# Hybrid layers with bidirectional gated linear attention, windowed attention and SSD scan

A Trainium2 kernel in Tile, and a series of changes to it. Each change is traced through the code, then its result is given.

Each layer runs gated linear attention over groups of 128-token tiles, then windowed softmax attention, an SSD scan and a gated output projection, for the sample tiles and one prompt tile `CT`. Most scratch memory is one SBUF tile `work`, which `PLAN` and `START` cut into named views per phase; `sb` deals the views of a tag in rotation, so a view is reused with no check that its data has been read. Since these views lie in one tile, dependencies are found from overlapping bytes, and conflicting accesses keep the order in which the code traces them. Python generators advanced by `step` and `run` set that order, so that projections, score matmuls and value matmuls of neighbouring tiles interleave. The tensor engine accumulates in PSUM tiles tagged `d`, `m` and `s`, and the vector, scalar and GPSIMD engines do the elementwise work.

## The inputs

The reference program's inputs, by name, type and shape:

~~~text
x_prompt: float32 [1, 128, 1024]
x_sample: float32 [1, 2048, 1024]
c: float32 [1, 1024]
cache_k: float32 [1, 2, 128, 2, 64]
cache_v: float32 [1, 2, 128, 2, 64]
state_ssd: float32 [1, 2, 2, 8, 64, 128]
state_gla: float32 [1, 2, 2, 4, 32, 64]
c_ctx: float32 [1024]
w_ada: float32 [2, 1024, 3072]
b_ada: float32 [2, 3072]
norm_w: float32 [2, 1024]
w_in: float32 [2, 1024, 3120]
conv_w: float32 [2, 5, 1024]
conv_b: float32 [2, 1024]
ssd_a_log: float32 [2, 2, 8]
ssd_dt_bias: float32 [2, 2, 8]
ssd_d: float32 [2, 8]
ssd_norm_w: float32 [2, 512]
gla_gk_up: float32 [2, 2, 16, 128]
gla_gk_b: float32 [2, 2, 128]
gla_norm_w: float32 [2, 64]
attn_q_norm: float32 [2, 64]
attn_k_norm: float32 [2, 64]
attn_sink: float32 [2, 4]
w_out: float32 [2, 1024, 1024]
~~~

## The kernel

This version passes the check below. Parts that the changes do not touch are left out, as marked.

~~~python
import math
from contextlib import ExitStack
import numpy as np
import concourse.bass as bass
import concourse.tile as tile
from concourse import mybir
from concourse._compat import with_exitstack
F32 = mybir.dt.float32
F16 = mybir.dt.float16
BF16 = mybir.dt.bfloat16
I32 = mybir.dt.int32
AF = mybir.ActivationFunctionType
ALU = mybir.AluOpType
AX = mybir.AxisListType
PSUM = bass.MemoryType.PSUM
DRAM = bass.MemoryType.DRAM
P = 128
DM = 1024
KB = DM // P
GRID_W = 64
EPS = 1e-6
C_ID, C_TF, C_TB, C_GM, C_LO, C_OH, C_END = 0, 128, 256, 384, 512, 640, 656
def host_constants(nt):
    p = np.arange(P)
    row = p[:, None]
    ident = np.eye(P, dtype=np.float32)
    tri_f = (row <= p[None, :]).astype(np.float32)
    tri_b = (row >= p[None, :]).astype(np.float32)
    low = (row > p[None, :]).astype(np.float32)
    s, q = (p % 64)[:, None], np.arange(64)[None, :]
    gm = np.concatenate([s <= q, s >= q], axis=1).astype(np.float32)
    oh = ((row < 48) | ((row >= 64) & (row < 112))) & (row % 16 == np.arange(16)[None, :])
    base = np.concatenate([ident, tri_f, tri_b, gm, low, oh.astype(np.float32)], axis=1)
    inv = (np.float32(10000.0) ** (-np.arange(16, dtype=np.float32) / np.float32(16))).astype(np.float32)
    tok = np.arange(nt * P)
    pos = np.stack([tok // GRID_W, tok % GRID_W], axis=1).astype(np.float32)
    ang = pos[:, :, None] * inv[None, None, :]
    cos, sin = np.cos(ang).astype(np.float32), np.sin(ang).astype(np.float32)
    cos = np.stack([cos, cos], axis=2).reshape(nt, P, 64)
    sin = np.stack([-sin, sin], axis=2).reshape(nt, P, 64)
    rope = np.stack([cos, sin], axis=2)
    rope = np.ascontiguousarray(rope.transpose(1, 0, 2, 3).reshape(P, nt * 128))
    return np.ascontiguousarray(base), rope
PLAN = {
    "A": [("ups", 256, 1), ("am", 512, 2), ("at", 512, 2), ("h32", 512, 2), ("xjunk", 512, 1), ("qk", 512, 2), ("gv", 512, 2),
          ("ge", 512, 3), ("gk", 512, 1), ("gc", 512, 1), ("gkd", 512, 1), ("gqi", 512, 2), ("gki", 512, 1), ("gkt", 512, 1),
          ("gst", 512, 1), ("goa", 256, 1), ("lrt", 256, 1)],
    "C": [("bd", 1024, 2), ("goi", 256, 2), ("gqc", 256, 2), ("gov", 256, 2), ("gsq", 256, 1), ("gth", 256, 1)],
    "R": [("sl", 2048, 2)],
    "T": [("pts0", 1024, 1), ("pts1", 1024, 1), ("pr", 512, 4), ("qkx", 384, 2), ("asq", 384, 1), ("aqt", 256, 2), ("akt", 128, 4),
          ("av", 128, 5), ("ath", 256, 2), ("aot", 256, 1), ("ay", 256, 1), ("rope", 128, 2), ("kc", 128, 1)],
    "D": [("dbias", 16, 1), ("dal", 16, 1), ("dx", 272, 1), ("du", 272, 1), ("dw1", 272, 1), ("dln", 272, 1), ("dlam", 272, 1),
          ("dda", 272, 1), ("dacs", 272, 1), ("dtot", 272, 1), ("dr", 272, 1)],
    "S": [("SS", 64 * 2 + 1024 + 17 * 96 + 48, 1), ("acc", 512, 6), ("cth", 256, 1), ("s0", 512, 1), ("sx_", 512, 2), ("sbt", 256, 2), ("sat", 64, 2),
          ("sm", 512, 3), ("sxw", 512, 2), ("ssb", 512, 1), ("sy", 512, 2), ("sjd", 128, 1), ("scd", 8, 2)],
    "O": [("gate", 1024, 1), ("ym", 1024, 2), ("xs", 1024, 3), ("yt", 1024, 1), ("otm", 512, 2), ("sz", 512, 2), ("oyo", 512, 1),
          ("osb", 512, 1), ("ct", 256, 2), ("zjunk", 256, 1), ("oh32", 512, 2), ("oxj", 512, 1)],
    "M": [("rows", 128, 1), ("mr", 512, 1), ("bada", 512, 1), ("cond", 16, 1), ("ce", 16, 1), ("md", 32, 1), ("g0", 16, 1), ("ab", 32, 1)],
}
START = {"A": 0, "T": 0, "C": 8320, "R": 8320, "S": 0, "D": 7168, "O": 0}
WORDS = 12992
SLOTS = 7
@with_exitstack
def hybrid_kernel(ctx, tc, a, o):
    nc = tc.nc
    V, S, G, T, D = nc.vector, nc.scalar, nc.gpsimd, nc.tensor, nc.sync
    NT = a["x_sample"].shape[1] // P
    CT = NT
    NTT = NT + 1
    L = a["w_in"].shape[0]
    GROUPS = [[t for t in (2 * g, 2 * g + 1) if t < NT] for g in range((NT + 1) // 2)] + [[CT]]
    NG = len(GROUPS)
    small = ctx.enter_context(tc.tile_pool(name="small", bufs=2))
    big = ctx.enter_context(tc.tile_pool(name="big", bufs=1))
    psp = ctx.enter_context(tc.tile_pool(name="ps", bufs=1, space=PSUM))
    drp = ctx.enter_context(tc.tile_pool(name="dr", bufs=1, space=DRAM))
    def view(x, shape, dt=F32):
        n = math.prod(shape[1:])
        if dt in (BF16, F16):
            x = x[0:shape[0], 0:(n + 1) // 2].bitcast(dt)[:, 0:n]
        else:
            x = x[0:shape[0], 0:n]
        if len(shape) == 3:
            x = x.rearrange("p (a b) -> p a b", a=shape[1])
        elif len(shape) == 4:
            x = x.rearrange("p (a b c) -> p a b c", a=shape[1], b=shape[2])
        elif len(shape) == 5:
            x = x.rearrange("p (a b c d) -> p a b c d", a=shape[1], b=shape[2], c=shape[3])
        return x
    work = big.tile([P, WORDS], F32, name="work")
    slots = [big.tile([P, 2048], F32, name=f"slot{i}") for i in range(SLOTS)]
    stage = big.tile([P, 2048], F32, name="stage")
    where, turn = {}, {}
    for ph, items in PLAN.items():
        off = START.get(ph, 0)
        for name, words, n in items:
            where[name] = (ph, off, words, n)
            off += words * n
        assert off <= (WORDS if ph != "M" else 2048), (ph, off)
    m_slot = [None]
    def rot(xs, key):
        turn[key] = turn.get(key, -1) + 1
        return xs[turn[key] % len(xs)]
    def sb(tag, shape, dt=F32):
        if tag not in where:
            return small.tile(shape, dt, tag=tag, name=tag)
        ph, off, words, n = where[tag]
        off += words * rot(range(n), tag)
        return view((m_slot[0] if ph == "M" else work)[:, off:off + words], shape, dt)
    def arena(x):
        used = [0]
        def take(shape, dt=F32):
            n = math.prod(shape[1:])
            w = (n + 1) // 2 if dt in (BF16, F16) else n
            used[0] += w
            assert used[0] <= x.shape[1], (used[0], x.shape)
            return view(x[:, used[0] - w:used[0]], shape, dt)
        return take
    def psum(shape=None, tag="m"):
        return psp.tile(shape or [P, 512], F32, tag=tag, name="p" + tag, bufs={"d": 2, "m": 2, "s": 4}[tag])
    K = arena(big.tile([P, C_END + 128 + 64 + 64 + 128 + 512 + 8 + 132 + L * 161 + 646 + 512 + 4 * NTT + 2 * 512 + NTT * 48 + 8 + 384], F32, name="K"))
    cb = K([P, C_END])
    D.dma_start(cb, a["const_base"])
    ident = cb[:, C_ID:C_ID + 128]
    tri_f = cb[:, C_TF:C_TF + 128]
    tri_b = cb[:, C_TB:C_TB + 128]
    gmask = cb[:, C_GM:C_GM + 128].bitcast(I32)
    lower = cb[:, C_LO:C_LO + 128].bitcast(I32)
    ident_b = K([P, P], BF16)
    V.tensor_copy(ident_b, ident)
    ones = K([P, P])
    V.memset(ones, 1.0)
    neg_half = K([P, 64])
    V.memset(neg_half, -0.5)
    amask = K([P, 2, P], BF16)
    V.tensor_scalar(amask[:, 0], tri_f, -1.0, 1e30, ALU.add, ALU.mult)
    V.tensor_scalar(amask[:, 1], tri_b, -1.0, 1e30, ALU.add, ALU.mult)
    rmask = K([P, 2, 256])
    V.memset(rmask, 1.0)
    V.memset(rmask[:, 0].rearrange("p (c s) -> p c s", s=64)[:, :, 0:1], 0.0)
# ... lines 141 to 152 left out
    def rsqrt(out, var):
        n = var.shape[1]
        G.tensor_tensor(out, var, neg_half[:, :n], ALU.pow)
    def pow2_scale(amax, tag):
        cl = sb(tag + "cl", [P, 1])
        V.tensor_scalar(cl, amax, 1e-30, None, ALU.max)
        pb = sb(tag + "pb", [P, 1], I32)
        V.tensor_scalar(pb, cl.bitcast(I32), 0x7F800000, None, ALU.bitwise_and)
        rb = sb(tag + "rb", [P, 1], I32)
        V.tensor_scalar(rb, pb, -1.0, float(254 << 23), ALU.mult, ALU.add)
        c = sb(tag + "c", [P, 1])
        ci = sb(tag + "ci", [P, 1])
        V.tensor_scalar(c, rb.bitcast(F32), 2.0 ** 14, None, ALU.mult)
        V.tensor_scalar(ci, pb.bitcast(F32), 2.0 ** -14, None, ALU.mult)
        return c, ci
    def all_max(src, tag):
        r = sb(tag + "am", [P, 1])
        G.partition_all_reduce(r, src, P, bass.bass_isa.ReduceOp.max)
        return r
    filled = [0]
    def load_w(src, l, ranges, name, dst=None, row_scale=None):
# ... lines 174 to 190 left out
        if row_scale is None:
            V.tensor_tensor(inv, ci, hinv[l], ALU.mult)
        else:
            V.tensor_copy(inv, ci)
        return dst, inv
    def load_in(l, *ranges, name, dst=None):
        return load_w(a["w_in"], l, ranges, name, dst)
    def prod(out, lhs, rhs):
        n = 0
        for k in range(KB):
            for i, j in ((0, 1), (0, 0), (1, 0)):
                T.matmul(out, lhsT=lhs(i, k), rhs=rhs(j, k), start=(n == 0), stop=(n == 3 * KB - 1))
                n += 1
    HC = NT * P + 6
    HT = big.tile([P, 2, KB, HC + P + 2], F16, name="HT")
    for c0, c1 in ((0, 2), (2 + NT * P, HC), (HC + P, HC + P + 2)):
        V.memset(HT[:, :, :, c0:c1], 0.0)
    def hcol(t):
        return HC if t == CT else 2 + t * P
    def hs(t):
        return lambda j, k: HT[:, j, k, hcol(t):hcol(t) + P]
    x1 = [drp.tile([P, DM], F32, name=f"x1_{t}") for t in range(NTT)]
    ymix = [drp.tile([P, 512], F32, name=f"ymix_{t}") for t in range(NTT)]
    yacc = [drp.tile([P, 512], F32, name=f"yacc_{t}") for t in range(NTT)]
    oacc = [drp.tile([P, 256], F32, name=f"oacc_{t}") for t in range(NTT)]
    sqin = [drp.tile([P, 2, P], F32, name=f"sqin_{t}") for t in range(NTT)]
    gst = drp.tile([P, 2, 2 * NT, 64], F32, name="gst")
    gen = drp.tile([P, 2, 2 * NT, 64], F32, name="gen")
    grow = [drp.tile([2, DM], F32, name=f"grow_{l}") for l in range(L)]
    sct = [drp.tile([P, 2, P], F32, name=f"sct_{t}") for t in range(NTT)]
    sstb = [drp.tile([P, 512], F32, name=f"sstb_{t}") for t in range(NTT)]
    def x_in(l, t):
        if l:
            return x1[t]
        return a["x_prompt"][0] if t == CT else a["x_sample"][0, t * P:(t + 1) * P, :]
    def x_out(l, t):
        if l < L - 1:
            return x1[t]
        return o["y_prompt"][0] if t == CT else o["y_sample"][0, t * P:(t + 1) * P, :]
    vec, gsc, ssh, hinv = {}, {}, {}, {}
    def modulation(l, home, bufs):
# ... lines 232 to 252 left out
        def part(jj):
            nj = 4 if jj == 0 else 2
            bada = sb("bada", [P, 512])
            mr = sb("mr", [P, 512])
# ... lines 257 to 298 left out
        def gate():
            m_slot[0] = home
            mr = part(1)
            for j in range(2):
                D.dma_start(grow[l][:, 512 * j:512 * j + 512], mr[32 * j:32 * j + 2])
        return gate
    def normalise(l, t, x, hname, jname):
        ci = 1 if t == CT else 0
        ss = sb("ss", [P, 1])
        junk = sb(jname, [P, DM], BF16)
# ... lines 309 to 324 left out
    NCH = 2 * NT
# ... lines 326 to 350 left out
    def gla_group(l, s, g):
        tiles = GROUPS[g]
        n = len(tiles)
        W = n * P
# ... lines 355 to 365 left out
        for i, t in enumerate(tiles):
# ... lines 367 to 371 left out
            V.tensor_scalar(lr[:, i, 0:32], pv[:, 272:304], s.idl, None, ALU.mult)
        yield
        plr = psum(None, "s")
        for i in range(n):
# ... lines 376 to 412 left out
        S.copy(kt[:, :n], pk[:, :n])
        stg = None if tiles[0] == CT else sb("gst", [P, 2, 2, 2, 64])
        for c in range(2):
            pst = psum([P, 2, 2, 64], "s")
# ... lines 417 to 422 left out
            if stg is None:
                for d in range(2):
                    S.copy(s.sx[:, d, c + (2 if d == 0 else 0)], pst[:, d, 0])
            else:
                S.copy(stg[:, :, :n, c], pst[:, :, :n])
        if stg is not None:
# ... lines 429 to 450 left out
    def gla_states(l, s):
        sl = [sb("sl", [P, NCH, 64]) for _ in range(2)]
        D.dma_start(sl[0][:, 0], a["state_gla"][0, l, 0].rearrange("h k v -> (h k) v"))
        D.dma_start(sl[1][:, NCH - 1], a["state_gla"][0, l, 1].rearrange("h k v -> (h k) v"))
        D.dma_start(sl[0][:, 1:NCH], gst[:, 0, 0:NCH - 1])
        D.dma_start(sl[1][:, 0:NCH - 1], gst[:, 1, 1:NCH])
        for c in range(NCH - 1):
            V.scalar_tensor_tensor(sl[0][:, c + 1], sl[0][:, c], s.dec[:, 0, c:c + 1], sl[0][:, c + 1], ALU.mult, ALU.add)
            e = NCH - 1 - c
            V.scalar_tensor_tensor(sl[1][:, e - 1], sl[1][:, e], s.dec[:, 1, e:e + 1], sl[1][:, e - 1], ALU.mult, ALU.add)
        for d in range(2):
            D.dma_start(gen[:, d], sl[d])
        d0 = 2 * CT
        V.scalar_tensor_tensor(s.sx[:, 0, 2], s.sx[:, 0, 1], s.dec[:, 0, d0:d0 + 1], s.sx[:, 0, 2], ALU.mult, ALU.add)
        V.scalar_tensor_tensor(s.sx[:, 1, 1], s.sx[:, 1, 2], s.dec[:, 1, d0 + 1:d0 + 2], s.sx[:, 1, 1], ALU.mult, ALU.add)
        V.scalar_tensor_tensor(s.sx[:, 0, 3], s.sx[:, 0, 2], s.dec[:, 0, 2 * CT + 1:2 * CT + 2], s.sx[:, 0, 3], ALU.mult, ALU.add)
        V.scalar_tensor_tensor(s.sx[:, 1, 0], s.sx[:, 1, 1], s.dec[:, 1, 2 * CT:2 * CT + 1], s.sx[:, 1, 0], ALU.mult, ALU.add)
        D.dma_start(o["new_state_gla"][0, l, 0].rearrange("h k v -> (h k) v"), s.sx[:, 0, 3])
        D.dma_start(o["new_state_gla"][0, l, 1].rearrange("h k v -> (h k) v"), s.sx[:, 1, 0])
    def gla_out_begin(l, s):
        s.wg, s.ig = load_in(l, (2064, 2320), name="wgg")
        s.igh = sb("ggh", [P, 1])
        V.tensor_scalar(s.igh, s.ig, 0.5, None, ALU.mult)
        s.bd = [sb("bd", [P, 2, 2, 256]) for i in range(2)]
        for x in s.bd:
            G.memset(x, 0.0)
    def gla_out(l, s, t):
        bd = rot(s.bd, "sbd")
        oi = sb("goi", [P, 256])
        D.dma_start(oi, oacc[t])
        qi = sb("gqc", [P, 2, P])
        D.dma_start(qi, sqin[t])
        for hh in range(4):
            hp = slice(32 * hh, 32 * hh + 32)
            if t == CT:
                S.copy(bd[hp, :, :, 64 * hh:64 * hh + 64], s.sx[hp, :, 1:3, :])
            else:
                D.dma_start(bd[hp, :, :, 64 * hh:64 * hh + 64], gen[hp, :, 2 * t:2 * t + 2, :])
        po = psum()
        for c in range(2):
            cs = slice(64 * c, 64 * c + 64)
            for d in range(2):
                T.matmul(po[cs, 0:256], lhsT=qi[:, d, cs], rhs=bd[:, d, c], start=(d == 0), stop=(d == 1))
        ov = sb("gov", [P, 4, 64])
        ovf = ov.rearrange("p h d -> p (h d)")
        V.tensor_tensor(ovf, po[:, 0:256], oi, ALU.add)
        sq = sb("gsq", [P, 4, 64])
        S.activation(sq, ov, AF.Square)
        var = sb("gvar", [P, 4])
        V.tensor_reduce(var, sq, AX.X, ALU.add)
        V.tensor_scalar(var, var, 1.0 / 64, EPS, ALU.mult, ALU.add)
        rs = sb("grs", [P, 4])
        rsqrt(rs, var)
        V.tensor_scalar(rs, rs, s.igh, None, ALU.mult)
        pgg = psum(None, "d")
        prod(pgg[:, 0:256], hs(t), lambda j, k: s.wg[:, j, k, :])
        th = sb("gth", [P, 256])
        S.activation(th, pgg[:, 0:256], AF.Tanh, scale=s.igh)
        V.scalar_tensor_tensor(th, th, 1.0, pgg[:, 0:256], ALU.add, ALU.mult)
        G.tensor_tensor(ov, ov, rs.unsqueeze(2).to_broadcast([P, 4, 64]), ALU.mult)
        G.tensor_tensor(ovf, ovf, th, ALU.mult)
        D.dma_start(ymix[t][:, 0:256], ovf)
    class Att:
        pass
    def att_begin(l):
        s = Att()
        s.igh, s.nw, s.sink, s.vc, s.kct = k_att
        s.wq, s.iq = load_in(l, (2352, 2608), name="waq")
        s.wkv, s.ikv = load_in(l, (2608, 2864), name="wakv")
        s.wg, ig = load_in(l, (2864, 3120), name="wag")
        V.tensor_scalar(s.igh, ig, 0.5, None, ALU.mult)
        for hh in range(6):
            src = a["attn_q_norm"] if hh < 4 else a["attn_k_norm"]
            D.dma_start(s.nw[:, hh], src[l:l + 1, :].to_broadcast([P, 64]))
        D.dma_start(s.sink, a["attn_sink"][l:l + 1, :].to_broadcast([P, 4]))
        kc = sb("kc", [P, P])
        D.dma_start(kc, a["cache_k"][0, l].rearrange("s h d -> s (h d)"))
        D.dma_start(s.vc, a["cache_v"][0, l].rearrange("s h d -> s (h d)"))
        pt = psum()
        T.transpose(pt[:, 0:P], kc, ident)
        V.tensor_copy(s.kct, pt[:, 0:P])
        s.qt, s.kt, s.v = {}, {}, {}
        return s
    def att_project(l, s, t):
        pp = psum(None, "d")
        prod(pp[:, 0:256], hs(t), lambda j, k: s.wq[:, j, k, :])
        prod(pp[:, 256:512], hs(t), lambda j, k: s.wkv[:, j, k, :])
        x = sb("qkx", [P, 6, 64])
        S.activation(x[:, 0:4].rearrange("p (g k) d -> p g k d", g=2), pp[:, 0:256].rearrange("p (k g d) -> p g k d", k=2, g=2), AF.Copy, scale=s.iq)
        S.activation(x[:, 4:6].rearrange("p h d -> p (h d)"), pp[:, 256:384], AF.Copy, scale=s.ikv)
        v = s.v[t] = sb("av", [P, P])
        S.activation(v, pp[:, 384:512], AF.Copy, scale=s.ikv)
        sq = sb("asq", [P, 6, 64])
        G.tensor_tensor(sq, x, x, ALU.mult)
        var = sb("avar", [P, 6])
        V.tensor_reduce(var, sq, AX.X, ALU.add)
        V.tensor_scalar(var, var, 1.0 / 64, EPS, ALU.mult, ALU.add)
        rs = sb("ars", [P, 6])
        rsqrt(rs, var)
        V.tensor_tensor(x, x, rs.unsqueeze(2).to_broadcast([P, 6, 64]), ALU.mult)
        V.tensor_tensor(x, x, s.nw, ALU.mult)
        if t == CT:
            D.dma_start(o["new_cache_k"][0, l], x[:, 4:6])
            D.dma_start(o["new_cache_v"][0, l].rearrange("s h d -> s (h d)"), v)
        else:
            rope = sb("rope", [P, 2, 64])
            D.dma_start(rope, a["const_rope"][:, t * 128:(t + 1) * 128].rearrange("p (c d) -> p c d", c=2))
            cs, sn = rope[:, 0], rope[:, 1]
            r = sb("asq", [P, 6, 64])
            xv = x.rearrange("p h (a c e) -> p h a c e", a=2, c=2)
            rv = r.rearrange("p h (a c e) -> p h a c e", a=2, c=2)
            sv = sn.rearrange("p (a c e) -> p a c e", a=2, c=2)
            for c in range(2):
                G.tensor_tensor(rv[:, :, :, c], xv[:, :, :, 1 - c], sv[:, :, c].unsqueeze(1).to_broadcast([P, 6, 2, 16]), ALU.mult)
            V.tensor_tensor(x, x, cs.unsqueeze(1).to_broadcast([P, 6, 64]), ALU.mult)
            V.tensor_tensor(x, x, r, ALU.add)
        yield
        pt = psum()
        for gg in range(3):
            T.transpose(pt[:, gg * P:(gg + 1) * P], x[:, 2 * gg:2 * gg + 2].rearrange("p h d -> p (h d)"), ident)
        qt = s.qt[t] = sb("aqt", [P, 2, P])
        kt = s.kt[t] = sb("akt", [P, P])
        V.tensor_copy(qt, pt[:, 0:256].rearrange("p (g s) -> p g s", g=2))
        V.tensor_copy(kt, pt[:, 256:384])
    def att_blocks(s, t):
        if t == CT:
            return [(s.kt[t], s.v[t], None)]
        blocks = [(s.kct, s.vc, None)]
        if t > 0:
            blocks.append((s.kt[t - 1], s.v[t - 1], 0))
        blocks.append((s.kt[t], s.v[t], None))
        if t < NT - 1:
            blocks.append((s.kt[t + 1], s.v[t + 1], 1))
        return blocks
    def att_weights(l, s, t):
        blocks = att_blocks(s, t)
        nb = len(blocks)
        mx = sb("mx", [P, 4])
        sc = []
        for hh in range(4):
            kv, gg = hh // 2, hh % 2
            ks = slice(64 * kv, 64 * kv + 64)
            ps = psum(None, "s")
            for b, (kt, _, mk) in enumerate(blocks):
                bs = slice(b * P, (b + 1) * P)
                T.matmul(ps[:, bs], lhsT=s.qt[t][ks, gg], rhs=kt[ks], start=True, stop=(mk is None))
                if mk is not None:
                    T.matmul(ps[:, bs], lhsT=ident_b, rhs=amask[:, mk], start=False, stop=True)
            V.tensor_reduce(mx[:, hh:hh + 1], ps[:, :nb * P], AX.X, ALU.max)
            sc.append(ps)
            yield
        nm = sb("nm", [P, 4])
        V.scalar_tensor_tensor(nm, mx, 0.125, s.sink, ALU.mult, ALU.max)
        sd = sb("sd", [P, 4])
        V.tensor_tensor(sd, s.sink, nm, ALU.subtract)
        V.tensor_scalar(nm, nm, -1.0, None, ALU.mult)
        S.activation(sd, sd, AF.Exp)
        ls = sb("ls", [P, 4])
        s.pr = []
        for hh in range(4):
            pr = sb("pr", [P, 512])
            S.activation(pr[:, :nb * P], sc[hh][:, :nb * P], AF.Exp, scale=0.125, bias=nm[:, hh:hh + 1], accum_out=ls[:, hh:hh + 1])
            s.pr.append(pr)
        V.tensor_tensor(ls, ls, sd, ALU.add)
        s.rl = sb("rl", [P, 4])
        V.reciprocal(s.rl, ls)
        V.tensor_scalar(s.rl, s.rl, s.igh, None, ALU.mult)
    def att_values(l, s, t):
        blocks = att_blocks(s, t)
        nb = len(blocks)
        pts = [sb(f"pts{kv}", [P, 4, 2, P]) for kv in range(2)]
        pr, rl = s.pr, s.rl
        for hh in range(4):
            kv, gg = hh // 2, hh % 2
            pt = psum([P, 4, P])
            for b in range(nb):
                T.transpose(pt[:, b], pr[hh][:, b * P:(b + 1) * P], ident)
            V.tensor_copy(pts[kv][:, :nb, gg], pt[:, :nb])
            yield
        po = psum()
        for b in range(nb):
            for kv in range(2):
                ks = slice(64 * kv, 64 * kv + 64)
                T.matmul(po[ks, 0:256], lhsT=blocks[b][1][:, ks], rhs=pts[kv][:, b].rearrange("p g s -> p (g s)"), start=(b == 0), stop=(b == nb - 1))
        ot = sb("aot", [P, 2, P])
        S.copy(ot, po[:, 0:256].rearrange("p (g s) -> p g s", g=2))
        py = psum()
        for gg in range(2):
            T.transpose(py[:, gg * P:(gg + 1) * P], ot[:, gg], ident)
        pg = psum(None, "d")
        prod(pg[:, 0:256], hs(t), lambda j, k: s.wg[:, j, k, :])
        th = sb("ath", [P, 4, 64])
        thf = th.rearrange("p h d -> p (h d)")
        S.activation(thf, pg[:, 0:256], AF.Tanh, scale=s.igh)
        V.scalar_tensor_tensor(thf, thf, 1.0, pg[:, 0:256], ALU.add, ALU.mult)
        G.tensor_tensor(th, th, rl.unsqueeze(2).to_broadcast([P, 4, 64]), ALU.mult)
        y = sb("ay", [P, 256])
        V.tensor_tensor(y.rearrange("p (k g d) -> p k g d", k=2, g=2), thf.rearrange("p (k g d) -> p k g d", k=2, g=2),
                        py[:, 0:256].rearrange("p (g k d) -> p k g d", g=2, k=2), ALU.mult)
        D.dma_start(ymix[t][:, 256:512], y)
    class Ssd:
        pass
    def ssd_decays(l, s):
        N = NTT * 16
        def wide(tag, shape=None, dt=F32):
            return sb(tag, shape or [P, NTT, 16], dt)
        def flat(x):
            return x.rearrange("p t h -> p (t h)")
# ... lines 659 to 739 left out
    def ssd_enter(l, s, d, name):
        s0 = sb(name, [P, 4, P])
        D.dma_start(s0, a["state_ssd"][0, l, d].rearrange("(b h) p n -> (h p) b n", h=2))
        pt = psum([P, 4, P])
        for b in range(4):
            T.transpose(pt[:, b], s0[:, b], ident)
        s.h[d] = rot(k_hx, "hx")
        V.tensor_copy(s.h[d], pt.rearrange("p b n -> p (b n)"))
    def ssd_out_state(l, d, hx):
        pt = psum([P, 4, P])
        for b in range(4):
            T.transpose(pt[:, b], hx[:, b * P:(b + 1) * P], ident)
        st = sb("s0", [P, 4, P])
        V.tensor_copy(st, pt)
        D.dma_start(o["new_state_ssd"][0, l, d].rearrange("(b h) p n -> (h p) b n", h=2), st)
    def ssd_conv(l, s, g):
        tiles = GROUPS[g]
        W = P * len(tiles)
        c0 = hcol(tiles[0]) - 2
        accs = s.accs[g] = []
        for j in range(4):
            acc = sb("acc", [P, 2, 256])
            for jj in range(2):
# ... lines 763 to 771 left out
                if jj:
                    accs.append(acc)
                yield
    def bc8(x):
        return x.unsqueeze(2).to_broadcast([P, 8, 64])
    def ssd_scan(l, s, t, accs, i):
        def xb(b):
            return accs[b // 2][:, b % 2, i * P:(i + 1) * P]
# ... lines 780 to 788 left out
        S.copy(bt.rearrange("p g n -> p (g n)"), pb[:, 0:256])
        if t != CT:
            D.dma_start(sct[t], accs[3][:, :, i * P:(i + 1) * P])
        pa = psum()
# ... lines 793 to 801 left out
        for g in range(2):
            T.matmul(ps[:, g], lhsT=xb(4 + g), rhs=xb(6 + g), start=True, stop=True)
        yield
        cd = sb("scd", [P, 8])
        m = []
        for g in range(2):
# ... lines 808 to 820 left out
            V.scalar_tensor_tensor(cd[:, 4 * g:4 * g + 4], s.dt[:, t, 8 + 4 * g:12 + 4 * g], dg, s.dsk[:, 4 * g:4 * g + 4], ALU.mult, ALU.add)
        yield
        pst = []
        for d in range(2):
# ... lines 825 to 831 left out
        S.copy(sbk, pst[1])
        if t != CT:
            D.dma_start(sstb[t], sbk)
        hx = None if t == CT else s.h[0]
        if hx is not None:
            hn = rot(k_hx, "hx")
            G.tensor_tensor(hn.rearrange("p (h d) -> p h d", d=64), hx.rearrange("p (h d) -> p h d", d=64), bc8(s.dec[:, t, 0:8]), ALU.mult)
            V.tensor_tensor(hn, pst[0], hn, ALU.add)
            s.h[0] = hn
        else:
            hn = sb("sy", [P, 512])
            V.tensor_copy(hn, pst[0])
            ssd_out_state(l, 0, hn)
            ssd_out_state(l, 1, sbk)
        yield
        py = psum([P, 8, 64], "s")
        for hh in range(8):
# ... lines 849 to 852 left out
        if hx is not None:
# ... lines 854 to 858 left out
            V.tensor_tensor(y, py, y, ALU.add)
        else:
            V.tensor_tensor(y, py, xd, ALU.add)
        D.dma_start(yacc[t], y.rearrange("p h d -> p (h d)"))
# ... lines 863 to 877 left out
    def out_gate(l, s, ci):
        gt = sb("gate", [P, DM])
        D.dma_start(gt, grow[l][ci:ci + 1, :].to_broadcast([P, DM]))
        for j in range(4):
            js = slice(256 * j, 256 * j + 256)
            V.tensor_scalar(gt[:, js], gt[:, js], s.io[j], None, ALU.mult)
        return gt
    def out_tile(l, s, t):
# ... lines 886 to 898 left out
        V.scalar_tensor_tensor(sz, sz, 1.0, pz, ALU.add, ALU.mult)
        if t != CT:
            ct = sb("ct", [P, 2, P])
            D.dma_start(ct, sct[t])
# ... lines 903 to 914 left out
        for j in range(2):
            js = slice(256 * j, 256 * j + 256)
            V.scalar_tensor_tensor(yf[:, js], yf[:, js], s.izh[j], sz[:, js], ALU.mult, ALU.mult)
        ss = sb("zss", [P, 2])
        for i in range(2):
            junk = sb("zjunk", [P, 512], BF16)
            S.activation(junk, ym[:, 512 * i:512 * i + 512], AF.Square, accum_out=ss[:, i:i + 1])
        V.tensor_scalar(ss[:, 0:1], ss[:, 0:1], 1.0 / 512, EPS, ALU.mult, ALU.add)
        V.tensor_scalar(ss[:, 1:2], ss[:, 1:2], 512.0, None, ALU.max)
        rs = sb("zrs", [P, 2])
        rsqrt(rs, ss)
        pb = sb("zpb", [P, 1], I32)
        V.tensor_scalar(pb, rs[:, 1:2].bitcast(I32), 0x7F800000, None, ALU.bitwise_and)
        c = sb("zc", [P, 2])
        V.tensor_scalar(c[:, 1:2], pb.bitcast(F32), 2.0 ** 14, None, ALU.mult)
        V.tensor_tensor(c[:, 0:1], rs[:, 0:1], c[:, 1:2], ALU.mult)
        rb = sb("zrb", [P, 1], I32)
        V.tensor_scalar(rb, pb, -1.0, float(254 << 23), ALU.mult, ALU.add)
        sc = sb("osc", [P, 1])
        V.tensor_scalar(sc, rb.bitcast(F32), 2.0 ** -14, None, ALU.mult)
        for i in range(2):
            V.tensor_scalar(ym[:, 512 * i:512 * i + 512], ym[:, 512 * i:512 * i + 512], c[:, i:i + 1], None, ALU.mult)
        yield
        yt = sb("yt", [P, 2, KB, P], F16)
        for hf in range(2):
            pt = psum([P, 4, P])
            for b in range(4):
                T.transpose(pt[:, b], ym[:, (4 * hf + b) * P:(4 * hf + b + 1) * P], ident)
            S.copy(yt[:, 0, 4 * hf:4 * hf + 4], pt)
            V.tensor_tensor(yt[:, 1, 4 * hf:4 * hf + 4], pt, yt[:, 0, 4 * hf:4 * hf + 4], ALU.subtract)
        yield
        if t in (CT, NT - 1):
            s.gate = out_gate(l, s, 1 if t == CT else 0)
        for j2 in range(2):
            po = psum(None, "d")
            for jj in range(2):
                prod(po[:, 256 * jj:256 * jj + 256], lambda q, k: yt[:, q, k, :], lambda q, k: s.wo[2 * j2 + jj][:, q, k, :])
            js = slice(512 * j2, 512 * j2 + 512)
            tm = sb("otm", [P, 512])
            V.scalar_tensor_tensor(tm, po, sc, s.gate[:, js], ALU.mult, ALU.mult)
            G.tensor_tensor(xs[:, js], xs[:, js], tm, ALU.add)
        D.dma_start(x_out(l, t), xs)
        if l + 1 < L:
            yield
            normalise(l + 1, t, xs, "oh32", "oxj")
    def halves(x):
        return [x[:, 0:1024], x[:, 1024:2048]]
    def run(*gens):
        for x in gens:
            if x is not None:
                for _ in x:
                    pass
    def step(x):
        if x is not None:
            next(x, None)
    def gla_phase(l, s, order, before=None):
        prev = None
        for n, g in enumerate(order):
            if before:
                before(n, g)
            cur = gla_group(l, s, g)
            step(cur)
            run(prev)
            prev = cur
        run(prev)
    x0 = halves(slots[6])
    def enter(n, g):
        for t in GROUPS[g]:
            x = rot(x0, "x0")
            D.dma_start(x, x_in(0, t))
            normalise(0, t, x, "h32", "xjunk")
        if n == 1:
            gate()
    gate = modulation(0, slots[5], [h for i in (2, 3, 4) for h in halves(slots[i])])
    gla = gla_begin(0)
    gla_phase(0, gla, [NG - 1] + list(range(NG - 1)), enter)
    for l in range(L):
        gla_states(l, gla)
        att = att_begin(l)
        gla_out_begin(l, gla)
        pro = {t: att_project(l, att, t) for t in [CT] + list(range(NT))}
        run(pro[CT])
        step(pro[0])
        run(att_weights(l, att, CT))
        step(pro.get(1))
        run(pro[0])
        run(att_values(l, att, CT))
        gla_out(l, gla, CT)
        step(pro.get(2) if NT > 2 else None)
        run(pro.get(1) if NT > 1 else None)
        run(att_weights(l, att, 0))
        for t in range(NT):
            if t + 3 < NT:
                step(pro[t + 3])
            if t + 2 < NT:
                run(pro[t + 2])
            va = att_values(l, att, t)
            we = att_weights(l, att, t + 1) if t + 1 < NT else None
            for _ in range(4):
                step(va)
                step(we)
            run(va, we)
            gla_out(l, gla, t)
            if t == 0 and l + 1 < L:
                modulation(l + 1, slots[(filled[0] + 2) % SLOTS], halves(slots[(filled[0] + 1) % SLOTS]))()
        ssd = ssd_begin(l)
        order = [NG - 1] + list(range(NG - 1))
        run(ssd_conv(l, ssd, order[0]))
        for n, g in enumerate(order):
            nxt = ssd_conv(l, ssd, order[n + 1]) if n + 1 < NG else None
            for i, t in enumerate(GROUPS[g]):
                sc = ssd_scan(l, ssd, t, ssd.accs[g], i)
                for _ in range(4):
                    step(sc)
                    for _ in range(2 // len(GROUPS[g])):
                        step(nxt)
                run(sc)
            run(nxt)
        out_begin(l, ssd)
        tiles = [out_tile(l, ssd, t) for t in [CT] + list(range(NT - 1, -1, -1))]
        step(tiles[0])
        for n in range(NTT):
            step(tiles[n])
            if n + 1 < NTT:
                step(tiles[n + 1])
            step(tiles[n])
            if n:
                step(tiles[n - 1])
        run(tiles[NTT - 1])
        if l + 1 < L:
            gla = gla_begin(l + 1)
            gla_phase(l + 1, gla, [NG - 1] + list(range(NG - 2, -1, -1)))
def build(shapes, consts):
    import concourse.bacc as bacc
    nc = bacc.Bacc("TRN2", target_bir_lowering=False, num_devices=1)
    f32 = mybir.dt.from_np(np.dtype("float32"))
    a = {n: nc.dram_tensor(f"in_{n}_dram", s, f32, kind="ExternalInput").ap() for n, s in shapes.items()}
    for n, x in consts.items():
        a[n] = nc.dram_tensor(f"in_{n}_dram", x.shape, f32, kind="ExternalInput").ap()
    depth = shapes["w_in"][0]
    outs = {
        "y_prompt": shapes["x_prompt"], "y_sample": shapes["x_sample"],
        "new_cache_k": (1, depth, P, 2, 64), "new_cache_v": (1, depth, P, 2, 64),
        "new_state_ssd": (1, depth, 2, 8, 64, P), "new_state_gla": (1, depth, 2, 4, 32, 64),
    }
    o = {n: nc.dram_tensor(f"out_{i}_dram", outs[n], f32, kind="ExternalOutput").ap() for i, n in enumerate(_OUTS)}
    with tile.TileContext(nc) as tc:
        hybrid_kernel(tc, a, o)
    return nc
def kernel(**inputs):
    from concourse.bass_utils import run_bass_kernel_spmd
    arrays = {n: np.ascontiguousarray(x) for n, x in inputs.items()}
    base, rope = host_constants(arrays["x_sample"].shape[1] // P)
    consts = {"const_base": base, "const_rope": rope}
    nc = build({n: x.shape for n, x in arrays.items()}, consts)
    feed = {f"in_{n}_dram": x for n, x in {**arrays, **consts}.items()}
    r = run_bass_kernel_spmd(nc, [feed], core_ids=[0])
    return tuple(r.results[0][f"out_{i}_dram"] for i in range(len(_OUTS)))
_OUTS = ["y_prompt", "y_sample", "new_cache_k", "new_cache_v", "new_state_ssd", "new_state_gla"]
~~~

## The check

Each version is built for the chip and then run in the instruction-level simulator with its race detector on. The run must end, and the outputs must be finite and agree with the reference within bounds. A version can fail by a data race (a PSUM bank conflict among them), a semaphore race, a deadlock, NaN or inf, wrong values, a read of memory that it has not written, or a refusal by the build. The simulator fills memory that was never written with NaN and refuses most reads of bytes that still belong to an earlier tile. Tile gives a tile its slot at its first write; tiles of one tag take their slots in the order in which the code first writes them, while other ready work may be reordered; a deadlock over slots is found when the kernel is built.

## Change 1, to the kernel above

~~~diff
--- before.py
+++ after.py
@@ -48,7 +48,7 @@
     "C": [("bd", 1024, 2), ("goi", 256, 2), ("gqc", 256, 2), ("gov", 256, 2), ("gsq", 256, 1), ("gth", 256, 1)],
     "R": [("sl", 2048, 2)],
     "T": [("pts0", 1024, 1), ("pts1", 1024, 1), ("pr", 512, 4), ("qkx", 384, 2), ("asq", 384, 1), ("aqt", 256, 2), ("akt", 128, 4),
-          ("av", 128, 5), ("ath", 256, 2), ("aot", 256, 1), ("ay", 256, 1), ("rope", 128, 2), ("kc", 128, 1)],
+          ("av", 128, 4), ("ath", 256, 2), ("aot", 256, 1), ("ay", 256, 1), ("rope", 128, 2), ("kc", 128, 1)],
     "D": [("dbias", 16, 1), ("dal", 16, 1), ("dx", 272, 1), ("du", 272, 1), ("dw1", 272, 1), ("dln", 272, 1), ("dlam", 272, 1),
           ("dda", 272, 1), ("dacs", 272, 1), ("dtot", 272, 1), ("dr", 272, 1)],
     "S": [("SS", 64 * 2 + 1024 + 17 * 96 + 48, 1), ("acc", 512, 6), ("cth", 256, 1), ("s0", 512, 1), ("sx_", 512, 2), ("sbt", 256, 2), ("sat", 64, 2),
~~~

The `av` tag of phase `T` goes from five rotating views of `work` to four, and the tags listed after it start 128 words lower. Two things are to be checked: whether the moved views from `ath` to `kc` overlap no other live view of `work`, and whether each `s.v[t]` keeps its contents until the last `att_values` that reads it through `att_blocks`.

The tags of `T` lie end to end from word 0. `av` now spans words 6272 to 6784, `ath` ends at 7296, `aot` at 7552, `ay` at 7808, `rope` at 8064 and `kc` at 8192. Phase `C` starts at 8320, and the moved views stay inside words that `T` already owned, so they meet no other live view.

`att_project` takes its `av` view before its `yield`: in the first layer `CT` has index 0 and tile t has index t + 1. `sl` holds 2048 words, 32 states of 64, so the plan is sized for NT of 16. At t = 1, `step(pro[t + 3])` takes index 5 for tile 4. With four views this is view 1, which is `s.v[0]`, and `S.activation(v, pp[:, 384:512], AF.Copy, scale=s.ikv)` overwrites it.

`att_values(l, att, t)` is traced after that write, and for t = 1 `att_blocks` still lists `s.v[t - 1]`. The bytes overlap, so the matmul waits for the write and then multiplies the probabilities of tile 0's block by the values of tile 4. This repeats through t = 12, so the sample attention is wrong.

Verdict: it gives wrong values.

Result: the version gave wrong values.

~~~text
output 0 (1, 128, 1024): relative error 1.654e-05 (under 2e-2 is asked for); farthest at (0, 126, 891): 127.70346069335938 for 127.71830749511719
output 1 (1, 2048, 1024): relative error 3.515e-02 (under 2e-2 is asked for); farthest at (0, 389, 942): 106.38108825683594 for 55.419471740722656
output 2 (1, 2, 128, 2, 64): relative error 5.919e-06 (under 2e-2 is asked for); farthest at (0, 1, 126, 1, 48): 3.987612724304199 for 3.9880905151367188
output 3 (1, 2, 128, 2, 64): relative error 5.983e-06 (under 2e-2 is asked for); farthest at (0, 1, 126, 0, 50): -4.452190399169922 for -4.452438831329346
output 4 (1, 2, 2, 8, 64, 128): relative error 3.416e-05 (under 2e-2 is asked for); farthest at (0, 1, 0, 6, 44, 40): 138.63458251953125 for 138.6112518310547
[cut]
~~~

## Change 2, to the kernel above

~~~diff
--- before.py
+++ after.py
@@ -48,7 +48,7 @@
     "C": [("bd", 1024, 2), ("goi", 256, 2), ("gqc", 256, 2), ("gov", 256, 2), ("gsq", 256, 1), ("gth", 256, 1)],
     "R": [("sl", 2048, 2)],
     "T": [("pts0", 1024, 1), ("pts1", 1024, 1), ("pr", 512, 4), ("qkx", 384, 2), ("asq", 384, 1), ("aqt", 256, 2), ("akt", 128, 4),
-          ("av", 128, 5), ("ath", 256, 2), ("aot", 256, 1), ("ay", 256, 1), ("rope", 128, 2), ("kc", 128, 1)],
+          ("av", 128, 4), ("ath", 256, 2), ("aot", 256, 1), ("ay", 256, 1), ("rope", 128, 2), ("kc", 128, 1)],
     "D": [("dbias", 16, 1), ("dal", 16, 1), ("dx", 272, 1), ("du", 272, 1), ("dw1", 272, 1), ("dln", 272, 1), ("dlam", 272, 1),
           ("dda", 272, 1), ("dacs", 272, 1), ("dtot", 272, 1), ("dr", 272, 1)],
     "S": [("SS", 64 * 2 + 1024 + 17 * 96 + 48, 1), ("acc", 512, 6), ("cth", 256, 1), ("s0", 512, 1), ("sx_", 512, 2), ("sbt", 256, 2), ("sat", 64, 2),
@@ -564,7 +564,6 @@
                 G.tensor_tensor(rv[:, :, :, c], xv[:, :, :, 1 - c], sv[:, :, c].unsqueeze(1).to_broadcast([P, 6, 2, 16]), ALU.mult)
             V.tensor_tensor(x, x, cs.unsqueeze(1).to_broadcast([P, 6, 64]), ALU.mult)
             V.tensor_tensor(x, x, r, ALU.add)
-        yield
         pt = psum()
         for gg in range(3):
             T.transpose(pt[:, gg * P:(gg + 1) * P], x[:, 2 * gg:2 * gg + 2].rearrange("p h d -> p (h d)"), ident)
@@ -992,22 +991,17 @@
         gla_states(l, gla)
         att = att_begin(l)
         gla_out_begin(l, gla)
-        pro = {t: att_project(l, att, t) for t in [CT] + list(range(NT))}
-        run(pro[CT])
-        step(pro[0])
+        att_project(l, att, CT)
+        att_project(l, att, 0)
         run(att_weights(l, att, CT))
-        step(pro.get(1))
-        run(pro[0])
         run(att_values(l, att, CT))
         gla_out(l, gla, CT)
-        step(pro.get(2) if NT > 2 else None)
-        run(pro.get(1) if NT > 1 else None)
+        if NT > 1:
+            att_project(l, att, 1)
         run(att_weights(l, att, 0))
         for t in range(NT):
-            if t + 3 < NT:
-                step(pro[t + 3])
             if t + 2 < NT:
-                run(pro[t + 2])
+                att_project(l, att, t + 2)
             va = att_values(l, att, t)
             we = att_weights(l, att, t + 1) if t + 1 < NT else None
             for _ in range(4):
~~~

`att_project` loses its `yield` and becomes a plain function called once per tile, at most two tiles ahead, and `av` goes from five views to four. Two things are to be checked: whether four `av` views hold every block that `att_values` has yet to read when tile `t + 2` is projected, and whether each `s.qt[t]` stays in its `aqt` view until `att_weights` reads it.

Counted within a layer, `CT` takes `av` index 0 and tile t takes index t + 1. In the loop, `att_project(l, att, t + 2)` takes index t + 3, and with four views it reuses that of index t - 1, which is tile t - 2, or `CT` at t = 1. `att_values` for t reads tiles t - 1, t and t + 1, later iterations read none earlier than t, and `run(att_values(l, att, CT))` precedes the loop. No block still to be read is overwritten. `akt` also has four views, and `att_weights` for t + 1 reads tiles t to t + 2, so the same count covers it.

`aqt` has two views. Tile 1 takes index 2, the view of `CT`, after `run(att_weights(l, att, CT))`. Tile t + 2 takes index t + 3, the view of tile t, whose `att_weights` was run to its end before the loop for t = 0 and by `run(va, we)` in the preceding iteration otherwise. Each query view is thus read before it is rewritten. `qkx` is used within one call, and the four `pr` views are dealt only after `va` has finished.

Verdict: it passes the check.

Result: the version passed the check.

## Change 3, to the kernel above

~~~diff
--- before.py
+++ after.py
@@ -564,7 +564,6 @@
                 G.tensor_tensor(rv[:, :, :, c], xv[:, :, :, 1 - c], sv[:, :, c].unsqueeze(1).to_broadcast([P, 6, 2, 16]), ALU.mult)
             V.tensor_tensor(x, x, cs.unsqueeze(1).to_broadcast([P, 6, 64]), ALU.mult)
             V.tensor_tensor(x, x, r, ALU.add)
-        yield
         pt = psum()
         for gg in range(3):
             T.transpose(pt[:, gg * P:(gg + 1) * P], x[:, 2 * gg:2 * gg + 2].rearrange("p h d -> p (h d)"), ident)
~~~

The `yield` in `att_project` between the rotary step and the transposes is deleted, while the dictionary `pro` and its callers stay as they are. Two things are to be checked: whether `step` and `run` accept what `pro` then holds, and whether the `aqt`, `akt` and `av` views written for each tile still hold that tile when `att_weights` and `att_values` read them.

`pro = {t: att_project(l, att, t) for t in [CT] + list(range(NT))}` calls the function for each tile. Without a `yield` the body is no generator: every call runs whole and returns None. `run` skips None and `step` tests `x is not None`, so the callers accept the dictionary and add no work.

`sl` holds 2048 words, 32 states of 64, so the plan is sized for NT of 16 and the comprehension projects 17 tiles before any `att_weights`. In the first layer `CT` has index 0 and tile t has index t + 1. `aqt` has two views, so index 16 reuses the one of `CT`; `akt` has four, and index 16 reuses that of `CT` too; `av` has five, and index 15 reuses that of `CT`.

`run(att_weights(l, att, CT))` is traced after these writes and overlaps them in `work`. It therefore multiplies the queries of tile 15 by the keys of tile 15, and `att_values` for `CT` then reads the values of tile 14. Sample tiles read replaced views as well: tile 0 takes its queries from tile 14. Both token outputs are wrong, and so is what the next layer derives from them.

Verdict: it gives wrong values.

Result: the version gave wrong values.

~~~text
output 0 (1, 128, 1024): relative error 1.458e-01 (under 2e-2 is asked for); farthest at (0, 102, 68): 105.74838256835938 for 173.75704956054688
output 1 (1, 2048, 1024): relative error 2.359e-01 (under 2e-2 is asked for); farthest at (0, 890, 813): -19.045440673828125 for -141.63453674316406
output 2 (1, 2, 128, 2, 64): relative error 5.925e-02 (under 2e-2 is asked for); farthest at (0, 1, 65, 0, 23): -7.071177005767822 for -10.000288963317871
output 3 (1, 2, 128, 2, 64): relative error 6.064e-02 (under 2e-2 is asked for); farthest at (0, 1, 36, 1, 0): 3.0694243907928467 for 1.07542884349823
output 4 (1, 2, 2, 8, 64, 128): relative error 9.438e-02 (under 2e-2 is asked for); farthest at (0, 1, 1, 2, 16, 20): 45.64616775512695 for 134.71337890625
[cut]
~~~

## Change 4, on top of change 2

~~~diff
--- before.py
+++ after.py
@@ -57,7 +57,7 @@
           ("osb", 512, 1), ("ct", 256, 2), ("zjunk", 256, 1), ("oh32", 512, 2), ("oxj", 512, 1)],
     "M": [("rows", 128, 1), ("mr", 512, 1), ("bada", 512, 1), ("cond", 16, 1), ("ce", 16, 1), ("md", 32, 1), ("g0", 16, 1), ("ab", 32, 1)],
 }
-START = {"A": 0, "T": 0, "C": 8320, "R": 8320, "S": 0, "D": 7168, "O": 0}
+START = {"A": 0, "T": 0, "C": 8192, "R": 8192, "S": 0, "D": 7168, "O": 0}
 WORDS = 12992
 SLOTS = 7
 @with_exitstack
~~~

The start of phases `C` and `R` in `work` moves from word 8320 to word 8192. Two things are to be checked: whether the views of phase `T`, up to its last tag `kc`, all end at or below word 8192, and whether the moved `sl` and `C` views overlap no view of another phase whose contents are still to be read.

With `av` at four views the tags of `T` sum as follows: `pts0`, `pts1` and `pr` end at word 4096, `qkx` at 4864, `asq` at 5248, `aqt` at 5760, `akt` at 6272, `av` at 6784, `ath` at 7296, `aot` at 7552, `ay` at 7808, `rope` at 8064 and `kc` at 8192. `bd` and `sl` begin at 8192, so they share no word with `T`.

`sl` now ends at 12288 and `gth`, the last tag of `C`, also at 12288, below `WORDS`. The newly covered words are 8192 to 8320. Phase `A` has only `gc` there, words 7936 to 8448, and `gla_phase` drains every `gla_group` by `run(prev)` before `gla_states`. Phases `D`, `S` and `O` also reach these words, but `ssd_begin(l)` follows the last `gla_out`, and `run(tiles[NTT - 1])` ends phase `O` before the next `gla_states`.

Between `R` and `C` themselves, `D.dma_start(gen[:, d], sl[d])` is the last read of `sl`. `G.memset(x, 0.0)` on `bd` is traced later and overlaps it in `work`, so it waits for that read.

Verdict: it passes the check.

Result: the version passed the check.

## Change 5, to the kernel above

~~~diff
--- before.py
+++ after.py
@@ -48,7 +48,7 @@
     "C": [("bd", 1024, 2), ("goi", 256, 2), ("gqc", 256, 2), ("gov", 256, 2), ("gsq", 256, 1), ("gth", 256, 1)],
     "R": [("sl", 2048, 2)],
     "T": [("pts0", 1024, 1), ("pts1", 1024, 1), ("pr", 512, 4), ("qkx", 384, 2), ("asq", 384, 1), ("aqt", 256, 2), ("akt", 128, 4),
-          ("av", 128, 5), ("ath", 256, 2), ("aot", 256, 1), ("ay", 256, 1), ("rope", 128, 2), ("kc", 128, 1)],
+          ("av", 128, 4), ("ath", 256, 2), ("aot", 256, 1), ("ay", 256, 1), ("rope", 128, 2), ("kc", 128, 1)],
     "D": [("dbias", 16, 1), ("dal", 16, 1), ("dx", 272, 1), ("du", 272, 1), ("dw1", 272, 1), ("dln", 272, 1), ("dlam", 272, 1),
           ("dda", 272, 1), ("dacs", 272, 1), ("dtot", 272, 1), ("dr", 272, 1)],
     "S": [("SS", 64 * 2 + 1024 + 17 * 96 + 48, 1), ("acc", 512, 6), ("cth", 256, 1), ("s0", 512, 1), ("sx_", 512, 2), ("sbt", 256, 2), ("sat", 64, 2),
@@ -57,7 +57,7 @@
           ("osb", 512, 1), ("ct", 256, 2), ("zjunk", 256, 1), ("oh32", 512, 2), ("oxj", 512, 1)],
     "M": [("rows", 128, 1), ("mr", 512, 1), ("bada", 512, 1), ("cond", 16, 1), ("ce", 16, 1), ("md", 32, 1), ("g0", 16, 1), ("ab", 32, 1)],
 }
-START = {"A": 0, "T": 0, "C": 8320, "R": 8320, "S": 0, "D": 7168, "O": 0}
+START = {"A": 0, "T": 0, "C": 8192, "R": 8192, "S": 0, "D": 7168, "O": 0}
 WORDS = 12992
 SLOTS = 7
 @with_exitstack
@@ -564,7 +564,6 @@
                 G.tensor_tensor(rv[:, :, :, c], xv[:, :, :, 1 - c], sv[:, :, c].unsqueeze(1).to_broadcast([P, 6, 2, 16]), ALU.mult)
             V.tensor_tensor(x, x, cs.unsqueeze(1).to_broadcast([P, 6, 64]), ALU.mult)
             V.tensor_tensor(x, x, r, ALU.add)
-        yield
         pt = psum()
         for gg in range(3):
             T.transpose(pt[:, gg * P:(gg + 1) * P], x[:, 2 * gg:2 * gg + 2].rearrange("p h d -> p (h d)"), ident)
~~~

`av` goes from five views to four, phases `C` and `R` start at word 8192 instead of 8320, and the `yield` in `att_project` is deleted with its callers unchanged. Two things are to be checked: whether each tile's `aqt`, `akt` and `av` views hold its data until `att_weights` and `att_values` read them, and whether phase `T` ends no later than word 8192.

`att_project` now has no `yield`, so the comprehension that fills `pro` runs it whole for `CT` and then tiles 0 to NT - 1, and stores None. `sl` holds 2048 words, 32 states of 64, so the plan is sized for NT of 16 and 17 projections are traced before `run(att_weights(l, att, CT))`. The later `step` and `run` calls skip None.

In the first layer `CT` has index 0 and tile 15 has index 16. Sixteen is a multiple of 2 and of 4, so tile 15 rewrites the `aqt`, `akt` and `av` views of `CT`. `att_weights` for `CT` is traced after those writes, and the overlap in `work` makes it wait for them. It scores the queries of tile 15 against its keys. `att_values` then reads the values of tile 15, so the reuse of `av` views is a fault met only after the scores are already wrong.

`T` itself fits: with 512 words for `av`, `rope` ends at word 8064 and `kc` at 8192, where `bd` and `sl` start. The views do not collide across phases, yet the prompt and most sample tiles attend with data of other tiles.

Verdict: it gives wrong values.

Result: the version gave wrong values.

~~~text
output 0 (1, 128, 1024): relative error 1.482e-01 (under 2e-2 is asked for); farthest at (0, 57, 626): -39.2540283203125 for 19.079160690307617
output 1 (1, 2048, 1024): relative error 2.356e-01 (under 2e-2 is asked for); farthest at (0, 890, 813): -27.110992431640625 for -141.63453674316406
output 2 (1, 2, 128, 2, 64): relative error 5.970e-02 (under 2e-2 is asked for); farthest at (0, 1, 65, 0, 45): -3.073887348175049 for -5.822807312011719
output 3 (1, 2, 128, 2, 64): relative error 5.900e-02 (under 2e-2 is asked for); farthest at (0, 1, 51, 0, 11): -5.396417617797852 for -4.045365810394287
output 4 (1, 2, 2, 8, 64, 128): relative error 1.098e-01 (under 2e-2 is asked for); farthest at (0, 1, 1, 2, 16, 20): 31.334625244140625 for 134.71337890625
[cut]
~~~
